# A change to a kernel

A Trainium2 kernel in raw Bass. Each change is traced through the code before it is run; then its result is given, and at the end why.

## The inputs

From the reference program:

~~~python
D_MODEL = 1024
BATCH = 1
SEQ = 512
DEPTH = 2
CHUNK = 64
HEAD_DIM = 64
ROPE_THETA = 10000.0
EPS = 1e-6
NEG = -1e30
SWA_WINDOW = 128
SWA_CHUNKS = SWA_WINDOW // CHUNK
SWA_Q_HEADS = 8
SWA_KV_HEADS = 2
SWA_GROUP = SWA_Q_HEADS // SWA_KV_HEADS
SWA_WIDTH = SWA_Q_HEADS * HEAD_DIM
SWA_KV_WIDTH = SWA_KV_HEADS * HEAD_DIM
SSM_WIDTH = 256
SSM_GROUP_CH = 16
SSM_GROUPS = SSM_WIDTH // SSM_GROUP_CH
SSM_STATE = 64
SSM_DT_MIN = 1e-3
SSM_DT_MAX = 1e-1
FOX_HEADS = 4
FOX_WIDTH = FOX_HEADS * HEAD_DIM
FOX_BLOCK = 128
MIX_WIDTH = SWA_WIDTH + SSM_WIDTH + FOX_WIDTH
D_FF = 2816
IN_SIZES = (SWA_WIDTH, SWA_KV_WIDTH, SWA_KV_WIDTH, SSM_WIDTH, FOX_WIDTH, FOX_WIDTH, FOX_WIDTH, FOX_HEADS)
IN_WIDTH = sum(IN_SIZES)
IN_SPLITS = tuple(int(s) for s in np.cumsum(IN_SIZES)[:-1])
MIX_SPLITS = (SWA_WIDTH, SWA_WIDTH + SSM_WIDTH)
kernel_name = "hymba_swa_s5_fox_macaron_trunk"
~~~

The reference program's inputs, by name, type and shape:

~~~text
x: float32 [1, 512, 1024]
norm_gains: float32 [2, 6, 1024]
ffn1_gate: float32 [2, 1024, 2816]
ffn1_up: float32 [2, 1024, 2816]
ffn1_down: float32 [2, 2816, 1024]
w_in: float32 [2, 1024, 1796]
swa_sinks: float32 [2, 8]
ssm_lambda_re: float32 [2, 16, 64]
ssm_lambda_im: float32 [2, 16, 64]
ssm_log_dt: float32 [2, 16]
ssm_b_re: float32 [2, 16, 64, 16]
ssm_b_im: float32 [2, 16, 64, 16]
ssm_c_re: float32 [2, 16, 16, 64]
ssm_c_im: float32 [2, 16, 16, 64]
ssm_d: float32 [2, 256]
ssm_glu_w: float32 [2, 256, 256]
ssm_glu_b: float32 [2, 256]
fox_f_bias: float32 [2, 4]
mix_norm_gain: float32 [2, 1024]
w_out: float32 [2, 1024, 1024]
ffn2_gate: float32 [2, 1024, 2816]
ffn2_up: float32 [2, 1024, 2816]
ffn2_down: float32 [2, 2816, 1024]
~~~

## The kernel

This version passes the check below. Parts that the changes do not touch are left out, as marked.

~~~python
from contextlib import ExitStack
import numpy as np
import concourse.bass as bass
from concourse import mybir
F32 = mybir.dt.float32
F32R = mybir.dt.float32r
BF16 = mybir.dt.bfloat16
I32 = mybir.dt.int32
ALU = mybir.AluOpType
ACT = mybir.ActivationFunctionType
AX = mybir.AxisListType
P = 128
SEQ = 512
D_MODEL = 1024
DEPTH = 2
N_MLOAD = 3
D_FF = 2816
KD = D_MODEL // P
KF = D_FF // P
KH = KF // 2
TOK = SEQ // P
HD = 64
SWA_HEADS, FOX_HEADS = 8, 4
SWA_PAIRS, FOX_PAIRS = SWA_HEADS // 2, FOX_HEADS // 2
QA0, KA0, VA0, US0, QC0, KC0, VC0, FC0, IN_W = 0, 512, 640, 768, 1024, 1280, 1536, 1792, 1796
STATES = 64
ST = 16 * STATES // P
EPS = 1e-6
NEG = -1e30
SCALE = HD ** -0.5
TRAIL = 3
LAG_N, LAG_T, LAG_PV = 2, 3, 4
PROBS = 3
GELU_C = float(np.sqrt(2.0 / np.pi))
RAW_SLOTS, SPLIT_SLOTS = 4, 2
N_GU, N_DOWN, N_IN, N_OUT = 2 * KF, 2 * KD, 16, KD
U_GU1 = 0
U_DOWN1 = U_GU1 + N_GU
U_IN = U_DOWN1 + N_DOWN
U_OUT = U_IN + N_IN
U_GU2 = U_OUT + N_OUT
U_DOWN2 = U_GU2 + N_GU
U_LAYER = U_DOWN2 + N_DOWN
assert all(u % RAW_SLOTS == 0 for u in (U_DOWN1, U_IN, U_OUT, U_GU2, U_DOWN2, U_LAYER))
COLS = [("us0", US0), ("us1", US0 + P), ("fc", IN_W - P), ("ka", KA0), ("va", VA0),
        ("qa0", QA0), ("qa1", QA0 + P), ("qa2", QA0 + 2 * P), ("qa3", QA0 + 3 * P),
        ("kc0", KC0), ("vc0", VC0), ("qc0", QC0), ("kc1", KC0 + P), ("vc1", VC0 + P), ("qc1", QC0 + P)]
TILE = {name: m for m, (name, _) in enumerate(COLS)}
N_COLS = len(COLS)
N_AHEAD = TILE["kc0"]
PER_BANK = ((N_AHEAD + 1) // 2, N_COLS - (N_AHEAD + 1) // 2)
CUM0 = 96
ITEMS = [("swa", j, None, i, list(range(max(0, i - 1), i + 1))) for j in range(SWA_PAIRS) for i in range(TOK)]
ITEMS += [("fox", h // 2, h, i, list(range(i + 1))) for h in range(FOX_HEADS) for i in range(TOK)]
N_ITEMS = len(ITEMS)
N_PAIRS = SWA_PAIRS + FOX_PAIRS
def units_of(m):
    return (m, 1) if m < TILE["fc"] else (m, 2) if m == TILE["fc"] else (m + 1, 1)
def bank_of(m):
    return (m % 2, m // 2) if m < N_AHEAD else (1, N_AHEAD // 2 + m - N_AHEAD)
def last_item(pr):
    return (pr + 1) * TOK if pr < SWA_PAIRS else SWA_PAIRS * TOK + (pr - SWA_PAIRS + 1) * 2 * TOK
K_ID, K_CAUSAL, K_SWA, K_CMASK, K_COS, K_SIN = 0, 128, 256, 512, 640, 1152
K_ALL = 1664
R_GAIN, R_MIX, R_DSKIP, R_GLUB = 0, 96, 112, 116
R_A = 120
R_LRE, R_LIM, R_LDT = 0, 16, 32
R_B = 48
def constants():
    t = np.zeros((P, K_ALL), np.float32)
    q = np.arange(P)[:, None]
    k = np.arange(P)[None, :]
    t[:, K_ID:K_ID + P] = np.eye(P, dtype=np.float32)
    t[:, K_CAUSAL:K_CAUSAL + P] = np.where(k <= q, 0.0, NEG)
# ... lines 75 to 77 left out
    inv = (np.float32(10000.0) ** (-np.arange(0, HD, 2, dtype=np.float32) / np.float32(HD))).astype(np.float32)
    ang = np.arange(SEQ, dtype=np.float32)[:, None] * inv[None, :]
    row = np.arange(P)
    t[:, K_COS:K_COS + SEQ] = np.cos(ang).T[row % 32]
    sign = np.where(row % 64 < 32, -1.0, 1.0).astype(np.float32)[:, None]
    t[:, K_SIN:K_SIN + SEQ] = np.sin(ang).T[row % 32] * sign
    return t
def build(nc, x, norm_gains, ffn1_gate, ffn1_up, ffn1_down, w_in, swa_sinks, lam_re, lam_im, log_dt,
          b_re, b_im, c_re, c_im, d_skip, glu_w, glu_b, fox_f_bias, mix_gain, w_out,
          ffn2_gate, ffn2_up, ffn2_down, const, out):
    tables = nc.dram_tensor("ssm_tables", (DEPTH * ST, P, 2, SEQ), F32, kind="Internal").ap()
    with ExitStack() as ctx:
        def sb(name, shape, dt=F32):
            return ctx.enter_context(nc.sbuf_tensor(name, shape, dt))
        def sem(name):
            return ctx.enter_context(nc.semaphore(name))
        hT = sb("hT", [P, KD, SEQ])
        xl = sb("xl", [P, KD, SEQ], F32R)
        with ExitStack() as alias:
            yF = alias.enter_context(nc.sbuf_tensor("yF", [P, KD, SEQ], F32))
# ... lines 98 to 123 left out
        with ExitStack() as inside:
            Hh = inside.enter_context(nc.sbuf_tensor("Hh", [P, KF, SEQ], F32R))
            Hl = inside.enter_context(nc.sbuf_tensor("Hl", [P, KF, SEQ], F32R))
# ... lines 127 to 129 left out
        with ExitStack() as alias:
            yM = alias.enter_context(nc.sbuf_tensor("yM", [P, KD, SEQ], F32))
# ... lines 132 to 152 left out
        ps = [ctx.enter_context(nc.psum_tensor(f"ps{b}", [P, SEQ], F32)) for b in range(8)]
        PROJ, S_BANK, PT_BANK, PV_BANK, Y_BANK = (0, 1), (2, 3), 4, 0, 5
        BU_BANK, POST_BANK, PRE_BANK = (6, 7), 6, 7
        DOWN, OUT = (4, 5), (2, 3)
        GLU_BANK = (5, 7)
        BRANCH = ((6, 0, 3, 4 * P), (5, 4, 5, 2 * P), (7, 6, 7, 2 * P))
# ... lines 159 to 241 left out
        def view2(t):
            return t.rearrange("p a b -> p (a b)")
        PRE = {"ffn1": (0, 0, 0), "mixer": (1, 1, 2), "ffn2": (2, 3, 4)}
# ... lines 245 to 260 left out
            def load(n, slot, dst, src):
                sp.wait_ge(w_split, n + 1)
                sp.sem_inc(sp_gate, 1)
                sp.dma_start(dst, src).then_inc(landed[slot], 16)
            def columns(w, l, c0):
                return w[bass.ds(l, 1), :, c0].rearrange("a (k p) f -> p (a k) f", p=P)
            def ffn_loads(l, base_gu, base_down, gate, up, down):
                with sp.Fori(0, KF // 2) as j:
                    for i in range(4):
                        load(l * U_LAYER + j * 4 + base_gu + i, i, raw[:, i, 0:KD, :],
                             columns((gate, up)[i % 2], l, bass.ds(j * (2 * P) + (i // 2) * P, P)))
                with sp.Fori(0, KD // 2) as j:
                    for i in range(4):
                        rows = slice((i % 2) * KH * P, (i % 2 + 1) * KH * P)
                        load(l * U_LAYER + j * 4 + base_down + i, i, raw[:, i, :, :],
                             down[bass.ds(l, 1), rows, bass.ds(j * (2 * P) + (i // 2) * P, P)]
                             .rearrange("a (k p) f -> p (a k) f", p=P))
# ... lines 278 to 298 left out
        def _(pe):
# ... lines 300 to 313 left out
            def three(bank, slot, kw, kx, first, last):
                pe.matmul(bank, wh[:, slot, kw, :], xh[:, kx, :], start=first, stop=False)
                pe.matmul(bank, wh[:, slot, kw, :], xl[:, kx, :], start=False, stop=False)
                return pe.matmul(bank, wl[:, slot, kw, :], xh[:, kx, :], start=False, stop=last)
            def unit_x(n, slot, bank, k0=0, nk=KD):
                pe.wait_ge(w_split, n + RAW_SLOTS + 1)
                for k in range(nk):
                    mm = three(bank, slot, k, k0 + k, k0 + k == 0, k0 + k == KD - 1)
                mm.then_inc(unit_done, 1)
            def first_two(n, banks, xn, ks, sums=None):
                def one(i, k):
                    if k == 0:
                        pe.wait_ge(w_split, n + i + RAW_SLOTS + 1)
                    mm = three(ps[banks[i]][:, :], i, k, k, k == 0, k == KD - 1)
                    if k == KD - 1:
                        mm.then_inc(unit_done, 1)
                for k in ks:
                    pe.wait_ge(x_rdy, xn * KD + k + 1)
                    one(0, k)
                    if k >= TRAIL:
                        one(1, k - TRAIL)
                    if sums is not None and k:
                        sums(k - 1)
                if ks[-1] == KD - 1:
                    if sums is not None:
                        sums(KD - 1)
                    for k in range(KD - TRAIL, KD):
                        one(1, k)
            def pre_sums(pn):
                def one(d):
                    pe.wait_ge(psq, pn * KD + d + 1)
                    pe.matmul(ps[PRE_BANK][:, :], ones[:, :], sq[:, d % 2, :],
                              start=(d == 0), stop=(d == KD - 1)).then_inc(pre_mm, 1)
                return one
            def post_norm(dn):
                pe.wait_ge(y_used, dn + KD + 2)
                pe.matmul(ps[POST_BANK][:, :], ones[:, :], acc[:, :], start=True, stop=True).then_inc(post_sum, 1)
            def ffn(l, base_gu, base_down, f_ffn, which, d_base):
                _, xi, _ = PRE[which]
                def pair(j, i0):
                    for i in range(i0, 4):
                        if i % 2 == 0:
                            pe.wait_ge(gu_free, l * (2 * KF) + j * 2 + f_ffn * KF + i // 2 + 1)
                        unit_x(l * U_LAYER + j * 4 + base_gu + i, i % 2, ps[i][:, :])
# ... lines 358 to 381 left out
            def mixer(l):
                base = l * U_LAYER + U_IN
                def project(m):
                    b, turn_ = bank_of(m)
                    pe.wait_ge(proj_free[b], l * PER_BANK[b] + turn_ + 1)
                    u0, nu = units_of(m)
                    for h in range(nu):
                        unit_x(base + u0 + h, (u0 + h) % 2, ps[PROJ[b]][:, :], h * (KD // nu), KD // nu)
                def project_half(m, half):
                    b, turn_ = bank_of(m)
                    u = units_of(m)[0]
                    if half == 0:
                        pe.wait_ge(proj_free[b], l * PER_BANK[b] + turn_ + 1)
                        pe.wait_ge(w_split, base + u + RAW_SLOTS + 1)
                    for k in range(half * (KD // 2), (half + 1) * (KD // 2)):
                        mm = three(ps[PROJ[b]][:, :], u % 2, k, k, k == 0, k == KD - 1)
                    if half:
                        mm.then_inc(unit_done, 1)
# ... lines 400 to 412 left out
                def values(v):
                    pe.wait_ge(vt_rdy, l * 3 + v + 1)
                    if v:
                        pe.wait_ge(pt_rdy, l * N_ITEMS + VALUES_AT[v] - LAG_T + 1)
                    for t in range(TOK):
                        mm = pe.transpose(ps[PT_BANK][:, t * P:(t + 1) * P], vT[:, t * P:(t + 1) * P], ident[:, :])
                    mm.then_inc(vt_mm, 1)
                def ssm_in(t):
                    pe.wait_ge(bu_free, l * ST + t + 1)
                    if t == 0:
                        pe.wait_ge(bt_rdy, l * 2 + 2)
                        pe.wait_ge(us_rdy, l * 2 + 2)
                    q = 32 * (t % 4)
                    for ri in range(2):
                        mm = pe.matmul(ps[BU_BANK[ri]][:, :], bT[q:q + 32, ri, t // 4, :], us[q:q + 32, t // 4, :],
                                       start=True, stop=True)
                    mm.then_inc(bu_mm, 1)
                def ssm_out(t):
                    pe.wait_ge(hs_rdy, l * ST + t + 1)
                    q = 32 * (t % 4)
                    bank = ps[Y_BANK]
                    if t == 4:
                        pe.wait_ge(y0_rdy, l * 2 + 1)
                    for ri in range(2):
                        mm = pe.matmul(bank[q:q + 32, :], cT[:, ri, t // 4, q:q + 32], hst[:, ri, :],
                                       start=(ri == 0), stop=(ri == 1), skip_group_check=True)
                    mm.then_inc(sy_mm, 1)
# ... lines 440 to 464 left out
                def turn(n):
# ... lines 466 to 470 left out
                    for v in range(3):
                        if n == (VALUES_AT[v] - LAG_T + 1 if v else 0):
                            pe.wait_ge(v_rdy, l * 3 + v + 1)
                    c = 0
# ... lines 475 to 501 left out
                def branch_sum(d):
                    pe.wait_ge(psq, (l * 4 + 2) * KD + d + 1)
                    bank, first, last, _ = [b for b in BRANCH if b[1] <= d <= b[2]][0]
                    if d == 0:
                        pe.wait_ge(bu_free, l * ST + ST + 1)
                    if d == 4:
                        pe.wait_ge(gl_lg, l * 2 + 1)
                    pe.matmul(ps[bank][:, :], ones[:, :], sq[:, d % 2, :], start=(d == first),
                              stop=(d == last)).then_inc(pre_mm, 1)
                def glu():
                    pe.wait_ge(gl_v, l * 4 + 2)
                    for m in range(2):
                        for k in range(2):
                            mm = pe.matmul(ps[GLU_BANK[m]][:, :], gluw[:, k, m * P:(m + 1) * P], us[:, k, :],
                                           start=(k == 0), stop=(k == 1))
                        mm.then_inc(gl_mm, 1)
# ... lines 518 to 521 left out
                for m in range(2, N_AHEAD):
                    project(m)
                    if m in SSM_IN_AHEAD:
                        ssm_in(SSM_IN_AHEAD[m])
                    if m in SSM_OUT_AHEAD:
                        ssm_out(SSM_OUT_AHEAD[m])
                    if m == TILE["va"] + 2:
                        values(0)
                for s in range(N_ITEMS + LAG_PV):
                    if s in SSM_OUT_AT:
                        ssm_out(SSM_OUT_AT[s])
                    if s in SSM_IN_AT:
                        ssm_in(SSM_IN_AT[s])
                    if s < N_ITEMS:
                        scores(s)
# ... lines 537 to 542 left out
                    if s >= LAG_PV:
                        attend(s - LAG_PV)
                    if s in VALUES_AT:
                        values(VALUES_AT.index(s))
                    if s in SUM_AT:
                        branch_sum(SUM_AT[s])
# ... lines 549 to 555 left out
                def out_four(j, i0):
                    for i in range(i0, 4):
                        pe.wait_ge(y_used, l * (3 * KD) + KD + j * 4 + i + 1)
                        unit_x(l * U_LAYER + j * 4 + U_OUT + i, i % 2, ps[OUT[i % 2]][:, :])
# ... lines 560 to 575 left out
        def _(act):
# ... lines 577 to 590 left out
            def split(n, q, slot4, slot2, nk):
                act.wait_ge(landed[slot4], q * 16 + 16)
                act.wait_ge(unit_done, n + 1)
                act.activation(wh[:, slot2, 0:nk, :], raw[:, slot4, 0:nk, :], ACT.Copy).then_inc(w_hi, 1)
            def split_first(l, base, i, nk=KD):
                split(l * U_LAYER + base + i, l * (U_LAYER // 4) + base // 4, i, i, nk)
            def root(total, width, r, lns, ln_count, done):
                act.activation(r, total, ACT.Ln, bias=eps_t[:, :], scale=1.0 / width).then_inc(lns, 1)
                act.wait_ge(lns, ln_count)
                act.activation(r, r, ACT.Exp, scale=-0.5).then_inc(done, 1)
            def post_norm(l, q, next_base=None):
                if next_base is not None:
                    split_first(l, next_base, 0)
                act.wait_ge(post_sum, l * 3 + q + 1)
                root(ps[POST_BANK][:, :], D_MODEL, rstd[:, :], ln_rdy, l * 6 + 2 * q + 2, post_r)
                if next_base is not None:
                    split_first(l, next_base, 1)
            def pre_norm(l, which, split_third):
# ... lines 609 to 620 left out
            def square_out(dn, last_unit, bank):
                act.wait_ge(unit_done, last_unit + SPLIT_SLOTS + 1)
                act.wait_ge(y_used, dn + 1)
                act.activation(sq[:, bank % 2, :], ps[bank][:, :], ACT.Square).then_inc(sq_rdy, 1)
            def ffn(l, base_gu, base_down, f_ffn, d_base):
                def sigmoid(fn):
                    g, e = sig[:, 0, :], sig[:, 1, :]
                    act.wait_ge(si_v, fn * 4 + 1)
                    act.activation(e, g, ACT.Abs).then_inc(si_a, 1)
                    act.wait_ge(si_a, fn * 4 + 1)
                    act.activation(e, e, ACT.Exp, scale=-1.0).then_inc(si_a, 1)
                    act.wait_ge(si_a, fn * 4 + 2)
                    act.activation(e, e, ACT.Ln, bias=ones[:, 0:1]).then_inc(si_a, 1)
                    act.wait_ge(si_v, fn * 4 + 2)
                    act.activation(e, e, ACT.Exp).then_inc(si_a, 1)
                def high(fn, b, f_slice):
                    act.wait_ge(h_full, fn + 1)
                    act.activation(Hh[:, f_slice, :], full[:, b:b + 1, :], ACT.Copy).then_inc(h_hi, 1)
                def pair(j, i0):
                    for i in range(i0, 4):
                        if i0 == 0 or i == 3:
                            split(l * U_LAYER + j * 4 + base_gu + i, l * (U_LAYER // 4) + j + base_gu // 4, i, i % 2, KD)
                        f = j * 2 + i // 2 - 1
                        fn = l * (2 * KF) + f_ffn * KF + f
                        if i % 2 == 0:
                            sigmoid(fn)
                        else:
                            high(fn, 1 - i // 2, bass.ds(f, 1))
# ... lines 649 to 652 left out
                def down_pair(j, peeled):
                    for i in range(4):
                        n = l * U_LAYER + j * 4 + base_down + i
                        split(n, l * (U_LAYER // 4) + j + base_down // 4, i, i % 2, KH)
                        if peeled and i == 0:
                            sigmoid(fn)
                            high(fn, 1, bass.ds(KF - 1, 1))
                        if i % 2 == 1 and not (peeled and i == 1):
                            square_out(l * (3 * KD) + d_base + j * 2 + i // 2 - 1, n - 2, DOWN[1 - i // 2])
# ... lines 662 to 665 left out
            def mixer(l):
                base = l * U_LAYER + U_IN
                def matrices():
                    act.wait_ge(bt_mm, l * 2 + 1)
                    act.activation(bT[:, :, :, :].rearrange("p a b c -> p (a b c)"), ps[2][:, :], ACT.Copy).then_inc(bt_rdy, 1)
                    act.wait_ge(bt_mm, l * 2 + 2)
                    act.activation(view2(cT[:, 0, :, :]), ps[3][:, 0:2 * P], ACT.Copy).then_inc(act_c, 1)
                    act.activation(view2(cT[:, 1, :, :]), ps[3][:, 2 * P:4 * P], ACT.Copy, scale=-1.0).then_inc(bt_rdy, 1)
                def swap(m, r):
                    act.wait_ge(unit_done, base + units_of(m)[0] + SPLIT_SLOTS + 1)
                    if r:
                        act.wait_ge(qk_rdy, l * (1 + SWA_PAIRS) + r)
                    for q in range(4):
                        o = 32 * (q ^ 1)
                        act.activation(sig[o:o + 32, 1, :], ps[PROJ[bank_of(m)[0]]][32 * q:32 * q + 32, :],
                                       ACT.Copy).then_inc(swp if q == 3 else act_c, 1)
                def values(v):
                    act.wait_ge(vt_mm, l * 3 + v + 1)
                    dst = va[:, :, :] if v == 0 else vc[:, v - 1, :, :]
                    act.activation(view2(dst), ps[PT_BANK][:, :], ACT.Copy).then_inc(v_rdy, 1)
                def forget():
                    r = slice(CUM0, P)
                    act.wait_ge(f_abs, l + 1)
                    act.activation(full[r, 0, :], full[r, 0, :], ACT.Exp, scale=-1.0).then_inc(f_e, 1)
                    act.wait_ge(f_e, l + 1)
                    act.activation(full[r, 0, :], full[r, 0, :], ACT.Ln, bias=ones[r, 0:1]).then_inc(f_ln, 1)
                def split_unit(u):
                    split(base + u, l * (U_LAYER // 4) + (U_IN + u) // 4, u % 4, u % 2,
                          KD // 2 if units_of(TILE["fc"])[0] in (u, u - 1) else KD)
# ... lines 695 to 728 left out
                def turned(n):
                    kind, j, h, i, keys = ITEMS[n]
                    g = l * N_ITEMS + n
                    act.wait_ge(pt_mm, g + 1)
                    if n >= 2:
                        act.wait_ge(pv_mm, g - 1)
                    w = len(keys) * P * (2 if kind == "swa" else 1)
                    act.activation(probT[:, n % 2, 0:w], ps[PT_BANK][:, 0:w], ACT.Copy).then_inc(pt_rdy, 1)
                def pair_out(pr):
                    act.wait_ge(pv_mm, l * N_ITEMS + last_item(pr))
                    dst = qa[:, pr, :] if pr < SWA_PAIRS else qf[:, 2 * (pr - SWA_PAIRS), :]
                    act.activation(dst, ps[PV_BANK][:, :], ACT.Copy).then_inc(o_free, 1)
# ... lines 741 to 753 left out
                def sigmoid_of(z, c, done):
                    act.activation(z, z, ACT.Exp, scale=-c).then_inc(gl_a, 1)
                    act.wait_ge(gl_a, done + 1)
                    act.activation(z, z, ACT.Ln, bias=ones[:, 0:1]).then_inc(gl_a, 1)
                    act.wait_ge(gl_a, done + 2)
                    act.activation(z, z, ACT.Exp, scale=-1.0).then_inc(gl_a, 1)
                def branch_root(b):
                    bank, _, last, width = BRANCH[b]
                    act.wait_ge(pre_mm, (l * 4 + 2) * KD + last + 1)
                    if b == 0:
                        act.wait_ge(sy_mm, l * ST + ST)
                    root(ps[bank][:, :], width, branch_r[b], br_ln, l * 3 + b + 1, br_r)
                def x_high(d):
                    act.wait_ge(x_full, l * KD + d + 1)
                    act.activation(xh[:, d, :], full[:, d % 2, :], ACT.Copy).then_inc(x_hi, 1)
                for s in range(N_ITEMS + LAG_PV):
# ... lines 770 to 773 left out
                    for pr in range(N_PAIRS):
                        if s == last_item(pr) + LAG_PV - 1:
                            pair_out(pr)
                    if s in VALUES_AT:
                        values(VALUES_AT.index(s))
                    if s - 2 in PROJECT_AT and PROJECT_AT[s - 2] + 2 < N_COLS:
                        split_unit(units_of(PROJECT_AT[s - 2] + 2)[0])
# ... lines 781 to 802 left out
                def out_four(j, i0):
                    for i in range(i0, 4):
                        n = l * U_LAYER + j * 4 + U_OUT + i
                        split(n, l * (U_LAYER // 4) + j + U_OUT // 4, i, i % 2, KD)
                        square_out(l * (3 * KD) + KD + j * 4 + i - 2, n - 2, OUT[i % 2])
# ... lines 808 to 832 left out
        def _(dve):
            V = nc.vector
            steps = [0]
            def link(ins):
                steps[0] += 1
                ins.then_inc(dve_c, 1)
                dve.wait_ge(dve_c, steps[0])
# ... lines 840 to 856 left out
            def s(i):
                return ssm[:, i, :]
            def tt(o, a, b, op):
                link(V.tensor_tensor(s(o), s(a), s(b), op))
            link(V.tensor_scalar(s(LR), ps[0][:, P + R_LRE:P + R_LRE + 16], -1e-4, None, ALU.min))
            link(V.tensor_copy(s(LI), ps[0][:, P + R_LIM:P + R_LIM + 16]))
            link(V.tensor_copy(s(LDT), ps[0][:, P + R_LDT:P + R_LDT + 16]))
            dve.sem_inc(s_ssm, 1)
            dve.wait_ge(s_small, 32)
            link(V.tensor_scalar(nsinks[:, :, :], sinks[:, :, :], -1.0, None, ALU.mult))
            dve.wait_ge(s_act0, 1)
            tt(MAG, LR, DT, ALU.mult)
            dve.sem_inc(s_ssm, 1)
            tt(TH, LI, DT, ALU.mult)
            link(V.tensor_scalar(s(KK).bitcast(I32), s(TH), 1.0 / (2 * np.pi), None, ALU.mult))
            link(V.tensor_copy(s(T1), s(KK).bitcast(I32)))
            C1 = 6.28125
# ... lines 874 to 877 left out
            PI = float(np.nextafter(np.float32(np.pi), np.float32(0)))
# ... lines 879 to 884 left out
            tt(ABI, MAG, SN, ALU.mult)
            link(V.tensor_scalar(s(ABR), s(ABR), -1.0, None, ALU.add))
            tt(T1, LR, LR, ALU.mult)
            tt(T2, LI, LI, ALU.mult)
# ... lines 889 to 900 left out
            def low(n, slot4, slot2, nk):
                dve.wait_ge(w_hi, n + 1)
                V.tensor_tensor(wl[:, slot2, 0:nk, :], raw[:, slot4, 0:nk, :],
                                wh[:, slot2, 0:nk, :].bitcast(F32), ALU.subtract).then_inc(w_split, 1)
            def low_first(l, base, i):
                low(l * U_LAYER + base + i, i, i, KD)
            def x_low(l, which, d):
                _, xi, g = PRE[which]
                dve.wait_ge(x_hi, (l * 4 + xi) * KD + d + 1)
                V.scalar_tensor_tensor(xl[:, d, :], hT[:, d, :], prm[:, bass.ds(l * 48 + g * KD + d, 1)],
                                       xh[:, d, :].bitcast(F32), ALU.mult, ALU.subtract).then_inc(x_rdy, 1)
            def out_tile(l, dn, y, d, half, bank, which, first):
                dve.wait_ge(sq_rdy, dn + 1)
                V.tensor_scalar(y, ps[bank][:, :], prm[:, bass.ds(l * 48 + which * KD + d, 1)], half,
                                ALU.mult, ALU.mult).then_inc(yv, 1)
                if first:
                    V.tensor_copy(acc[:, :], sq[:, bank % 2, :]).then_inc(y_used, 1)
                else:
                    dve.wait_ge(y_used, dn + 2)
                    V.tensor_tensor(acc[:, :], acc[:, :], sq[:, bank % 2, :], ALU.add).then_inc(y_used, 1)
            def post_norm(l, q, y, next_which=None, next_base=None):
                qn = l * 3 + q
                if next_base is not None:
                    low_first(l, next_base, 0)
                dve.wait_ge(yv, qn * KD + KD)
                dve.wait_ge(post_r, qn + 1)
                for d in range(KD + 2):
                    if d < KD:
                        V.tensor_tensor(y(d), y(d), rstd[:, :], ALU.mult).then_inc(yn, 1)
                    if 1 <= d <= KD:
                        dve.wait_ge(yn, qn * KD + d)
                        V.tensor_tensor(hT[:, d - 1, :], hT[:, d - 1, :], y(d - 1), ALU.add).then_inc(h_new, 1)
                    if d == 1 and next_base is not None:
                        low_first(l, next_base, 1)
                    if d >= 2 and next_which is not None:
                        x_low(l, next_which, d - 2)
            def ffn(l, base_gu, base_down, f_ffn, d_base, post_gain):
                def silu(fn, b, between):
                    g, e = sig[:, 0, :], sig[:, 1, :]
                    V.tensor_tensor(g, ps[2 * b][:, :], rstd[:, :], ALU.mult).then_inc(si_v, 1)
                    between()
                    dve.wait_ge(si_a, fn * 4 + 3)
                    V.scalar_tensor_tensor(e, g, 0.0, e, ALU.min, ALU.subtract).then_inc(si_v, 1)
                    dve.wait_ge(si_a, fn * 4 + 4)
                    V.tensor_tensor(e, g, e, ALU.mult).then_inc(si_v, 1)
                    dve.wait_ge(si_v, fn * 4 + 3)
                    V.tensor_tensor(e, e, rstd[:, :], ALU.mult).then_inc(si_v, 1)
                def times_up(fn, b, n_up):
                    dve.wait_ge(unit_done, n_up + SPLIT_SLOTS + 1)
                    dve.wait_ge(si_v, fn * 4 + 4)
                    V.tensor_tensor(full[:, b, :], ps[2 * b + 1][:, :], sig[:, 1, :], ALU.mult).then_inc(h_full, 1)
                    dve.wait_ge(h_full, fn + 1)
                    dve.sem_inc(gu_free, 1)
                def low_h(fn, b, f_slice):
                    dve.wait_ge(h_hi, fn + 1)
                    V.tensor_tensor(Hl[:, f_slice, :], full[:, b:b + 1, :], Hh[:, f_slice, :].bitcast(F32),
                                    ALU.subtract).then_inc(h_lo, 1)
                def pair(j, i0, first_f=False):
                    for i in range(i0, 4):
# ... lines 960 to 965 left out
                        if i % 2 == 0:
                            dve.wait_ge(unit_done, n - 2 + SPLIT_SLOTS + 1)
                            silu(fn, b, (lambda: None) if first_f else
                                 (lambda: low_h(fn - 1, 1 - b, bass.ds(f - 1, 1))))
                        else:
# ... lines 971 to 995 left out
            def mixer(l):
                base = l * U_LAYER + U_IN
                mstep = [0]
                def mlink(ins):
                    mstep[0] += 1
                    ins.then_inc(dve_c, 1)
                    dve.wait_ge(dve_c, l * M_STEPS + setup + mstep[0])
                def complete(m):
                    u0, nu = units_of(m)
                    dve.wait_ge(unit_done, base + u0 + nu - 1 + SPLIT_SLOTS + 1)
                def free(m, done, count):
                    dve.wait_ge(done, count)
                    dve.sem_inc(proj_free[bank_of(m)[0]], 1)
                def rotate(m, r, scale, outs):
                    dve.wait_ge(swp, l * (1 + SWA_PAIRS) + r + 1)
                    mlink(V.scalar_tensor_tensor(sig[:, 0, :], ps[PROJ[bank_of(m)[0]]][:, :], scale, cosr[:, 0, :],
                                                 ALU.mult, ALU.mult))
                    dve.sem_inc(proj_free[bank_of(m)[0]], 1)
                    mlink(V.scalar_tensor_tensor(sig[:, 1, :], sig[:, 1, :], scale, cosr[:, 1, :], ALU.mult, ALU.mult))
                    for dst, rows in outs[:-1]:
                        V.tensor_tensor(dst, sig[rows, 0, :], sig[rows, 1, :], ALU.add).then_inc(dve_c, 1)
                        mstep[0] += 1
                    dst, rows = outs[-1]
                    V.tensor_tensor(dst, sig[rows, 0, :], sig[rows, 1, :], ALU.add).then_inc(qk_rdy, 1)
                def ssm_input(m):
                    complete(m)
                    V.tensor_tensor(us[:, m, :], ps[PROJ[bank_of(m)[0]]][:, :], rstd[:, :], ALU.mult).then_inc(us_rdy, 1)
                    free(m, us_rdy, l * 2 + m + 1)
                def value_columns(m, v):
                    complete(m)
                    if v:
                        dve.wait_ge(vt_mm, l * 3 + v)
                    V.tensor_tensor(vT[:, :], ps[PROJ[bank_of(m)[0]]][:, :], rstd[:, :], ALU.mult).then_inc(vt_rdy, 1)
                    free(m, vt_rdy, l * 3 + v + 1)
                def fox_tile(m, order):
                    complete(m)
                    name = COLS[m][0]
                    dst, scale = (qf, SCALE) if name[0] == "q" else (kf, 1.0)
                    for a in range(2):
                        rows = slice(HD * a, HD * a + HD)
                        V.scalar_tensor_tensor(dst[0:HD, 2 * int(name[2]) + a, :], ps[PROJ[bank_of(m)[0]]][rows, :], scale,
                                               rstd[rows, :], ALU.mult, ALU.mult).then_inc(fox_rdy if a else dve_c, 1)
                    mstep[0] += 1
                    free(m, fox_rdy, l * 4 + order + 1)
                def forget(m):
                    r = slice(CUM0, P)
                    complete(m)
                    mlink(V.tensor_tensor(full[r, 1, :], ps[PROJ[bank_of(m)[0]]][r, :], rstd[r, :], ALU.mult))
                    dve.sem_inc(proj_free[bank_of(m)[0]], 1)
                    mlink(V.tensor_scalar(full[r, 1, :], full[r, 1, :], fbias[r, bass.ds(l, 1)], None, ALU.add))
                    mlink(V.tensor_scalar(full[r, 0, :], full[r, 1, :], -1.0, None, ALU.mult))
                    mlink(V.tensor_tensor(full[r, 0, :], full[r, 0, :], full[r, 1, :], ALU.max))
                    dve.sem_inc(f_abs, 1)
                    mlink(V.tensor_scalar(full[r, 1, :], full[r, 1, :], 0.0, None, ALU.min))
                def forget_sum():
                    r = slice(CUM0, P)
                    dve.wait_ge(f_ln, l + 1)
                    mlink(V.tensor_tensor(full[r, 1, :], full[r, 1, :], full[r, 0, :], ALU.subtract))
                    mlink(V.tensor_tensor_scan(full[r, 0, :], ones[r, 0:1].to_broadcast([32, SEQ]), full[r, 1, :], 0.0,
                                               ALU.mult, ALU.add))
                    mlink(V.tensor_scalar(full[r, 1, :], full[r, 0, :], -1.0, None, ALU.mult))
                    dve.sem_inc(cum_rdy, 1)
                def ssm_tile(t):
# ... lines 1059 to 1063 left out
                    C, S = tab[:, t % 2, 0, :], tab[:, t % 2, 1, :]
# ... lines 1065 to 1076 left out
                def skip(T):
                    dve.wait_ge(sy_mm, l * ST + 4 * T + 4)
                    V.scalar_tensor_tensor(us[:, T, :], us[:, T, :], prm[:, bass.ds(R_DSKIP + l * 2 + T, 1)],
                                           ps[Y_BANK][:, :], ALU.mult, ALU.add).then_inc(y0_rdy, 1)
                def maxes(n):
                    kind, j, h, i, keys = ITEMS[n]
                    b = n % PROBS
                    nk = len(keys) * P
                    dve.wait_ge(s_mm, l * N_ITEMS + n + 1)
                    if kind == "swa":
                        mlink(V.tensor_reduce(stat[:, b, 0:2],
                                              ps[S_BANK[n % 2]][:, :].rearrange("p (a k) -> p a k", a=2)[:, :, 0:nk],
                                              AX.X, ALU.max, negate=True))
                        V.tensor_tensor(stat[:, b, 0:2], stat[:, b, 0:2],
                                        nsinks[:, bass.ds(l, 1), 2 * j:2 * j + 2].rearrange("p a h -> p (a h)"),
                                        ALU.min).then_inc(s_max, 1)
                    else:
                        V.tensor_reduce(stat[:, b, 0:1], ps[S_BANK[n % 2]][:, 0:nk], AX.X, ALU.max,
                                        negate=True).then_inc(s_max, 1)
                def norms(n):
                    kind, j, h, i, keys = ITEMS[n]
                    b = n % PROBS
                    nk = len(keys) * P
                    dve.wait_ge(s_exp, l * N_ITEMS + n + 1)
                    if kind == "swa":
                        mlink(V.tensor_tensor(stat[:, b, 2:4], stat[:, b, 2:4], stat[:, b, 4:6], ALU.add))
                        mlink(V.reciprocal(stat[:, b, 2:4], stat[:, b, 2:4]))
                        V.tensor_scalar(prob[:, b, 0:nk], prob[:, b, 0:nk], stat[:, b, 2:3], None,
                                        ALU.mult).then_inc(dve_c, 1)
                        mstep[0] += 1
                        V.tensor_scalar(prob[:, b, 2 * P:2 * P + nk], prob[:, b, 2 * P:2 * P + nk],
                                        stat[:, b, 3:4], None, ALU.mult).then_inc(s_prob, 1)
                    else:
                        mlink(V.reciprocal(stat[:, b, 2:3], stat[:, b, 2:3]))
                        V.tensor_scalar(prob[:, b, 0:nk], prob[:, b, 0:nk], stat[:, b, 2:3], None,
                                        ALU.mult).then_inc(s_prob, 1)
                def x_tile(d):
                    b = 0 if d < 4 else 1 if d < 6 else 2
                    src = qa[:, d, :] if d < 4 else us[:, d - 4, :] if d < 6 else qf[:, 2 * (d - 6), :]
                    dve.wait_ge(br_r, l * 3 + b + 1)
                    if d >= 2:
                        dve.wait_ge(x_rdy, (l * 4 + 2) * KD + d - 1)
                    V.scalar_tensor_tensor(full[:, d % 2, :], src, prm[:, bass.ds(R_MIX + l * 8 + d, 1)],
                                           branch_r[b], ALU.mult, ALU.mult).then_inc(x_full, 1)
                def x_tile_low(d):
                    dve.wait_ge(x_hi, (l * 4 + 2) * KD + d + 1)
                    V.tensor_tensor(xl[:, d, :], full[:, d % 2, :], xh[:, d, :].bitcast(F32),
                                    ALU.subtract).then_inc(x_rdy, 1)
                def low_unit(u):
                    low(base + u, u % 4, u % 2, KD // 2 if units_of(TILE["fc"])[0] in (u, u - 1) else KD)
                low_unit(2)
                dve.wait_ge(pre_r, l * 3 + 2)
                dve.wait_ge(m_load[0], l * (16 * N_MLOAD) + 16 * N_MLOAD)
                rotated = 0
                for u in range(2, N_AHEAD + 3):
                    if u > 2:
                        low_unit(u)
                    if u == 2:
                        ssm_input(0)
                    if u == 3:
                        ssm_input(1)
                        for i in range(2):
                            mlink(V.tensor_tensor(cosr[:, i, :], cosr[:, i, :], rstd[:, :], ALU.mult))
                    m = u - 3
                    name = COLS[m][0] if m >= TILE["fc"] else ""
                    if name == "fc":
                        forget(m)
                    elif name == "ka":
                        dve.wait_ge(kz_zero, l + 1)
                        rotate(m, rotated, 1.0, [(kz[64 * a:64 * a + 64, 2 * kv + a, :], slice(64 * kv, 64 * kv + 64))
                                                 for kv in range(2) for a in range(2)])
                        rotated += 1
                    elif name[:2] == "qa":
                        rotate(m, rotated, SCALE, [(qa[:, int(name[2]), :], slice(0, P))])
                        rotated += 1
                    elif name == "va":
                        value_columns(m, 0)
                    if m == TILE["fc"] + 2:
                        forget_sum()
                    if u in SSM_AHEAD:
                        ssm_tile(SSM_AHEAD[u])
                u2, a2, g2 = view2(us[:, :, :]), view2(rot[:, 0:2, :]), view2(gst[:, :, :])
                for s_ in range(N_ITEMS + LAG_N):
                    if s_ < N_ITEMS:
                        maxes(s_)
                    if s_ >= LAG_N:
                        norms(s_ - LAG_N)
                    if s_ in SSM_AT:
                        ssm_tile(SSM_AT[s_])
                    if s_ - 2 in PROJECT_AT:
                        m = PROJECT_AT[s_ - 2]
                        if COLS[m][0][0] == "v":
                            value_columns(m, 1 + int(COLS[m][0][2]))
                        else:
                            fox_tile(m, [n_ for n_, _ in COLS if n_[:2] in ("kc", "qc")].index(COLS[m][0]))
                        if m + 2 < N_COLS:
                            low_unit(units_of(m + 2)[0])
                    if s_ == 7:
                        skip(0)
                    if s_ == 16:
                        skip(1)
                        dve.wait_ge(y0_rdy, l * 2 + 2)
                        mlink(V.tensor_tensor(a2, u2, u2, ALU.mult))
                        mlink(V.tensor_scalar(a2, a2, 0.044715, 1.0, ALU.mult, ALU.add))
                        mlink(V.tensor_tensor(g2, a2, u2, ALU.mult))
                        V.tensor_scalar(g2, g2, -25.0, None, ALU.max).then_inc(gl_v, 1)
                    if s_ == 17:
                        dve.wait_ge(gl_a, l * 9 + 3)
                        V.tensor_tensor(u2, u2, g2, ALU.mult).then_inc(gl_v, 1)
                    if s_ == 20:
                        dve.wait_ge(gl_mm, l * 2 + 2)
                        for m in range(2):
                            V.tensor_scalar(gst[:, m, :], ps[GLU_BANK[m]][:, :],
                                            prm[:, bass.ds(R_GLUB + l * 2 + m, 1)], -40.0,
                                            ALU.add, ALU.max).then_inc(gl_lg, 1)
                    if s_ in (21, 22):
                        m = s_ - 21
                        dve.wait_ge(gl_a, l * 9 + 6 + 3 * m)
                        V.tensor_tensor(us[:, m, :], us[:, m, :], gst[:, m, :], ALU.mult).then_inc(gl_v, 1)
                    if s_ in XLO_AT:
                        x_tile_low(XLO_AT[s_])
                    if s_ in XHI_AT:
                        x_tile(XHI_AT[s_])
                    if s_ == 31:
                        low_first(l, U_OUT, 0)
                        low_first(l, U_OUT, 1)
                x_tile(6)
                x_tile(7)
                x_tile_low(6)
                x_tile_low(7)
                def out_four(j, i0):
                    for i in range(i0, 4):
                        low(l * U_LAYER + j * 4 + U_OUT + i, i, i % 2, KD)
                        d = j * 4 + i - 2
                        out_tile(l, l * (3 * KD) + KD + d, yM[:, bass.ds(d, 1), :].rearrange("p a n -> p (a n)"), d,
                                 1.0, OUT[i % 2], 3, i0 == 2 and i == 2)
                out_four(0, 2)
                with dve.Fori(1, N_OUT // 4) as j:
                    out_four(j, 0)
                for i in (2, 3):
                    out_tile(l, l * (3 * KD) + KD + 4 + i, yM[:, 4 + i, :], 4 + i, 1.0, OUT[i % 2], 3, False)
                assert mstep[0] == M_STEPS, (mstep[0], M_STEPS)
            M_STEPS = 8 + 2 + 5 + 2 * SWA_PAIRS + 4 + 4 * SWA_PAIRS * TOK + FOX_HEADS * TOK + 3
            with dve.Fori(0, DEPTH) as l:
                low_first(l, U_GU1, 0)
                low_first(l, U_GU1, 1)
                for d in range(KD):
                    x_low(l, "ffn1", d)
                ffn(l, U_GU1, U_DOWN1, 0, 0, 1)
                post_norm(l, 0, lambda d: yF[:, d, :], "mixer", U_IN)
                mixer(l)
                post_norm(l, 1, lambda d: yM[:, d, :], "ffn2", U_GU2)
                ffn(l, U_GU2, U_DOWN2, 1, 2 * KD, 5)
                post_norm(l, 2, lambda d: yF[:, d, :])
        @block.gpsimd
        def _(pool):
            G = nc.gpsimd
            def await_(semaphore, value):
                pool.wait_ge(semaphore, value)
                pool.sem_inc(pool_gate, 1)
            (LR, LI, LDT, DT, MAG, TH, KK, RR, SN, SH, CS, ABR, ABI, T1, T2, DEN, ZR, ZI) = range(18)
            pool.memset(fbias[:, :], 0.0).then_inc(pool_c, 1)
            pool.wait_ge(pool_c, 1)
            pool.dma_start(fbias[P - FOX_HEADS:P, :], fox_f_bias.rearrange("l h -> h l"),
                           allow_slow_non_contiguous=True).then_inc(s_small, 16)
            pool.dma_start(sinks[:, :, :].rearrange("p l h -> p (l h)"),
                           swa_sinks.rearrange("l h -> (l h)").unsqueeze(0).to_broadcast([P, DEPTH * SWA_HEADS]))\
                .then_inc(s_small, 16)
            pool.wait_ge(s_ssm, 4)
            LOG1, LOG32 = 5, 4
            batch_steps = 2 + 2 * (LOG1 + LOG32)
            with pool.Fori(0, DEPTH) as l:
                n = [0]
                layer0 = l * (batch_steps + ST * 4) + 1
                def settle(ins):
                    n[0] += 1
                    ins.then_inc(pool_c, 1)
                    await_(pool_c, layer0 + n[0])
                def wide(i, w):
                    return wk[:, i, :].unsqueeze(2).to_broadcast([P, ST, w])
                def doubling(t, log):
                    G.memset(t[:, 0, :, 0:1], 1.0)
                    settle(G.memset(t[:, 1, :, 0:1], 0.0))
                    for w in [2 ** i for i in range(log)]:
                        lo, hi = slice(0, w), slice(w, 2 * w)
                        a = tabt[:, 0, 0:ST * w].rearrange("p (c w) -> p c w", w=w)
                        b = tabt[:, 1, 0:ST * w].rearrange("p (c w) -> p c w", w=w)
                        G.tensor_tensor(a, t[:, 1, :, lo], wide(1, w), ALU.mult)
                        G.tensor_tensor(b, t[:, 1, :, lo], wide(0, w), ALU.mult)
                        G.tensor_tensor(t[:, 0, :, hi], t[:, 0, :, lo], wide(0, w), ALU.mult)
                        G.tensor_tensor(t[:, 1, :, hi], t[:, 0, :, lo], wide(1, w), ALU.mult)
                        G.tensor_tensor(wk[:, 2:4, :], wk[:, 0:2, :], wk[:, 0:2, :], ALU.mult)
                        settle(G.tensor_tensor(wk[:, 4, :], wk[:, 0, :], wk[:, 1, :], ALU.mult))
# ... lines 1270 to 1280 left out
                        def fine(r):
                            return tab1[:, r, bass.ds(c, 1), :].to_broadcast([P, 8, 32])
                        def coarse(r):
                            return tab32[:, r, bass.ds(c, 1), 8 * half:8 * half + 8]\
                                .rearrange("p c a -> p (c a)").unsqueeze(2).to_broadcast([P, 8, 32])
                        def grid(t, r):
                            return t[:, r, :].rearrange("p (a b) -> p a b", b=32)
                        G.tensor_tensor(grid(tabw, 0), coarse(0), fine(0), ALU.mult)
                        G.tensor_tensor(grid(tabt, 0), coarse(1), fine(1), ALU.mult)
                        G.tensor_tensor(grid(tabw, 1), coarse(0), fine(1), ALU.mult)
                        G.tensor_tensor(grid(tabt, 1), coarse(1), fine(0), ALU.mult).then_inc(pool_c, 1)
                        k = layer0 + batch_steps + c * 4 + 2 * half
                        await_(pool_c, k + 1)
                        G.tensor_tensor(tabw[:, 0, :], tabw[:, 0, :], tabt[:, 0, :], ALU.subtract)
                        G.tensor_tensor(tabw[:, 1, :], tabw[:, 1, :], tabt[:, 1, :], ALU.add).then_inc(pool_c, 1)
                        await_(pool_c, k + 2)
                        pool.dma_start(tables[bass.ds(l * ST + c, 1), :, :, half * (SEQ // 2):(half + 1) * (SEQ // 2)]
                                       .rearrange("c p r s -> p (c r) s"), tabw[:, :, :]).then_inc(tab_st, 16)
                        await_(tab_st, l * (32 * ST) + c * 32 + half * 16 + 16)
            pool.wait_ge(s_small, 32)
            setup = 1 + DEPTH * (batch_steps + ST * 4)
            def load_table(l, t):
                pool.dma_start(tab[:, t % 2, :, :],
                               tables[bass.ds(l * ST + t, 1)].rearrange("c p r s -> p (c r) s")).then_inc(tab_ld[t % 2], 16)
            with pool.Fori(0, DEPTH) as l:
                n = [0]
                def settle(ins):
                    n[0] += 1
                    ins.then_inc(pool_c, 1)
                    await_(pool_c, l * POOL_STEPS + setup + n[0])
                await_(y_used, l * (3 * KD) + KD + 2)
                for ri, (b, c) in enumerate(((b_re, c_re), (b_im, c_im))):
                    for g in range(2):
                        pool.dma_start(bnat[64 * g:64 * g + 64, ri, :, :],
                                       b[bass.ds(l, 1)].rearrange("a (t g) s c -> g s (a t) c", g=2)[g]).then_inc(m_load[1], 16)
                    pool.dma_start(cnat[:, ri, :, :],
                                   c[bass.ds(l, 1)].rearrange("a (T g) c s -> (g c) (a T) s", T=2)).then_inc(m_load[1], 16)
                pool.dma_start(cmask[:, :], const[:, K_CMASK:K_COS]).then_inc(m_load[0], 16)
                pool.dma_start(view2(cosr[:, :, :]), const[:, K_COS:K_ALL]).then_inc(m_load[0], 16)
                pool.dma_start(gluw[:, :, :], glu_w[bass.ds(l, 1)].rearrange("a (k p) n -> p (a k) n", p=P)).then_inc(m_load[0], 16)
                load_table(l, 0)
                load_table(l, 1)
                await_(m_load[1], l * 96 + 96)
                zr = ssm[:, ZR, bass.ds(l * ST, ST)].unsqueeze(2).to_broadcast([P, ST, 16])
                zi = ssm[:, ZI, bass.ds(l * ST, ST)].unsqueeze(2).to_broadcast([P, ST, 16])
                t1 = gst[:, 0, 0:P].rearrange("p (a b) -> p a b", b=16)
                t2 = gst[:, 0, P:2 * P].rearrange("p (a b) -> p a b", b=16)
                G.memset(bbd[:, :, :, :], 0.0)
                for ri in range(2):
                    G.tensor_tensor(t1, bnat[:, ri, :, :], zr, ALU.mult)
                    settle(G.tensor_tensor(t2, bnat[:, 1 - ri, :, :], zi, ALU.mult))
                    for g in range(2):
                        r = slice(64 * g, 64 * g + 64)
                        settle(G.tensor_tensor(bbd[r, ri, :, 16 * g:16 * g + 16], t1[r], t2[r],
                                               ALU.add if ri else ALU.subtract))
                pool.sem_inc(bb_rdy, 1)
                await_(m_load[0], l * 48 + 48)
                for ri in range(2):
                    for T in range(2):
                        for g in range(2):
                            last = G.tensor_tensor(cbd[:, ri * 2 + T, g * 64:g * 64 + 64], cnat[:, ri, T, :],
                                                   cmask[:, g * 64:g * 64 + 64], ALU.mult)
                settle(last)
                pool.sem_inc(bb_rdy, 1)
                G.memset(kz[:, :, :], 0.0).then_inc(kz_zero, 1)
                await_(kz_zero, l + 1)
                G.memset(kf[HD:HD + 2, :, :], 1.0)
                settle(G.memset(qf[HD:HD + 2, :, :], 1.0))
                for t in range(ST):
                    g = l * ST + t
                    await_(sc_rdy, (g + 1) * 2)
                    if t:
                        await_(sy_mm, g)
                    C, S = tab[:, t % 2, 0, :], tab[:, t % 2, 1, :]
                    im_s, im_c = view2(tabw[:, :, :]), view2(tabt[:, :, :])
                    G.tensor_tensor(hst[:, 0, :], gst[:, 0, :], C, ALU.mult)
                    G.tensor_tensor(im_s, gst[:, 1, :], S, ALU.mult)
                    G.tensor_tensor(hst[:, 1, :], gst[:, 0, :], S, ALU.mult)
                    settle(G.tensor_tensor(im_c, gst[:, 1, :], C, ALU.mult))
                    G.tensor_tensor(hst[:, 0, :], hst[:, 0, :], im_s, ALU.subtract)
                    G.tensor_tensor(hst[:, 1, :], hst[:, 1, :], im_c, ALU.add).then_inc(hs_rdy, 1)
                    if t + 2 < ST:
                        await_(hs_rdy, g + 1)
                        load_table(l, t + 2)
                    if 1 <= t <= FOX_HEADS:
                        await_(cum_rdy, l + 1)
                        h = t - 1
                        r = P - FOX_HEADS + h
                        pool.dma_start(qf[HD:HD + 1, h, :], full[r:r + 1, 0, :]).then_inc(aug_ld, 16)
                        pool.dma_start(kf[HD + 1:HD + 2, h, :], full[r:r + 1, 1, :]).then_inc(aug_ld, 16)
                assert n[0] == POOL_STEPS
EXP_LN_SET = 6
POOL_STEPS = 2 + 4 + 2 + ST
SQUARE_AT = {12: 0, 13: 1, 16: 2, 20: 3, 22: 4, 23: 5, 28: 6}
SUM_AT = {13: 0, 14: 1, 17: 2, 21: 3, 23: 4, 24: 5, 29: 6}
PROJECT_AT = {0: 9, 4: 10, 8: 11, 12: 12, 16: 13, 19: 14}
VALUES_AT = (None, 7, 19)
SSM_IN_AHEAD, SSM_IN_AT = {2: 0, 5: 1, 8: 2}, {1: 3, 3: 4, 5: 5, 8: 6, 10: 7}
SSM_OUT_AHEAD, SSM_OUT_AT = {6: 0}, {1: 1, 3: 2, 5: 3, 8: 4, 10: 5, 12: 6, 15: 7}
SSM_AHEAD, SSM_AT = {4: 0, 7: 1, 10: 2}, {1: 3, 4: 4, 6: 5, 9: 6, 11: 7}
XHI_AT = {24: 0, 25: 1, 26: 2, 27: 3, 28: 4, 29: 5}
XLO_AT = {25: 0, 26: 1, 27: 2, 28: 3, 29: 4, 30: 5}
_INS = ["x", "norm_gains", "ffn1_gate", "ffn1_up", "ffn1_down", "w_in", "swa_sinks", "ssm_lambda_re",
        "ssm_lambda_im", "ssm_log_dt", "ssm_b_re", "ssm_b_im", "ssm_c_re", "ssm_c_im", "ssm_d", "ssm_glu_w",
        "ssm_glu_b", "fox_f_bias", "mix_norm_gain", "w_out", "ffn2_gate", "ffn2_up", "ffn2_down"]
def kernel(**inputs):
    import concourse.bacc as bacc
    from concourse.bass_utils import run_bass_kernel_spmd
    nc = bacc.Bacc("TRN2", target_bir_lowering=False, num_devices=1)
    arrays, args = {}, []
    for name in _INS:
        a = np.ascontiguousarray(inputs[name])
        arrays[f"in_{name}"] = a
        args.append(nc.dram_tensor(f"in_{name}", a.shape, mybir.dt.from_np(a.dtype), kind="ExternalInput").ap())
    arrays["const"] = constants()
    args.append(nc.dram_tensor("const", (P, K_ALL), F32, kind="ExternalInput").ap())
    args.append(nc.dram_tensor("out", (1, SEQ, D_MODEL), F32, kind="ExternalOutput").ap())
    build(nc, *args)
    r = run_bass_kernel_spmd(nc, [arrays], core_ids=[0])
    return r.results[0]["out"]
~~~

## The check

Each version is built for the chip and then run in the instruction-level simulator with its race detector on. The run must end, and the outputs must be finite and agree with the reference within bounds. A version can fail by a data race, a semaphore race, a deadlock, NaN or inf, wrong values, a read of memory that it has not written, or a refusal by the build. The simulator fills memory that was never written with NaN and refuses most reads of bytes that still belong to an earlier tile.

## Change 1, to the kernel above

~~~diff
--- before.py
+++ after.py
@@ -1171,7 +1171,7 @@
                             fox_tile(m, [n_ for n_, _ in COLS if n_[:2] in ("kc", "qc")].index(COLS[m][0]))
                         if m + 2 < N_COLS:
                             low_unit(units_of(m + 2)[0])
-                    if s_ == 7:
+                    if s_ == 5:
                         skip(0)
                     if s_ == 16:
                         skip(1)
@@ -1374,10 +1374,10 @@
 SQUARE_AT = {12: 0, 13: 1, 16: 2, 20: 3, 22: 4, 23: 5, 28: 6}
 SUM_AT = {13: 0, 14: 1, 17: 2, 21: 3, 23: 4, 24: 5, 29: 6}
 PROJECT_AT = {0: 9, 4: 10, 8: 11, 12: 12, 16: 13, 19: 14}
-VALUES_AT = (None, 7, 19)
-SSM_IN_AHEAD, SSM_IN_AT = {2: 0, 5: 1, 8: 2}, {1: 3, 3: 4, 5: 5, 8: 6, 10: 7}
-SSM_OUT_AHEAD, SSM_OUT_AT = {6: 0}, {1: 1, 3: 2, 5: 3, 8: 4, 10: 5, 12: 6, 15: 7}
-SSM_AHEAD, SSM_AT = {4: 0, 7: 1, 10: 2}, {1: 3, 4: 4, 6: 5, 9: 6, 11: 7}
+VALUES_AT = (None, 8, 20)
+SSM_IN_AHEAD, SSM_IN_AT = {2: 0, 4: 1, 7: 2}, {0: 3, 3: 4, 5: 5, 8: 6, 10: 7}
+SSM_OUT_AHEAD, SSM_OUT_AT = {5: 0, 8: 1}, {1: 2, 4: 3, 7: 4, 9: 5, 12: 6, 14: 7}
+SSM_AHEAD, SSM_AT = {4: 0, 6: 1, 9: 2}, {1: 3, 4: 4, 6: 5, 9: 6, 11: 7}
 XHI_AT = {24: 0, 25: 1, 26: 2, 27: 3, 28: 4, 29: 5}
 XLO_AT = {25: 0, 26: 1, 27: 2, 28: 3, 29: 4, 30: 5}
 _INS = ["x", "norm_gains", "ffn1_gate", "ffn1_up", "ffn1_down", "w_in", "swa_sinks", "ssm_lambda_re",
~~~

### Trace

1. Hunks in order.
 - DVE mixer loop: `skip(0)` moves from `s_ == 7` to `s_ == 5`. It touches `us[:, 0]`, Y_BANK (bank 5), `sy_mm`, `y0_rdy`.
 - `VALUES_AT`: 7, 19 become 8, 20. Touches `vT`, PT_BANK 4, `vc`, `vt_mm`, `v_rdy`, `pt_rdy`.
 - `SSM_IN_*`: in(1) at m=4, in(2) at m=7, in(3) at s=0. Banks 6, 7, `bu_free`, `bu_mm`.
 - `SSM_OUT_*`: out(0) at m=5, out(1) at m=8, then 2@1, 3@4, 4@7, 5@9, 6@12, 7@14. Bank 5, `hst`, `hs_rdy`, `sy_mm`.
 - `SSM_AHEAD`: tile 1 at u=6, tile 2 at u=9.

2. Coverage. The PE ahead loop is m=2..8 (`N_AHEAD` is 9), so keys 2, 4, 7 and 5, 8 are all reached. The DVE loop is u=2..11, so 4, 6, 9 are reached. Each of tiles 0..7 appears once, in ascending order, in all three streams. `mstep` counts are position-independent, so the M_STEPS assertion holds.

3. Does `skip(0)` at 5 get its data? It waits `sy_mm >= l*ST + 4`, which is out(3), now at PE s=4 and ahead of scores(5), which DVE already needs for `maxes(5)`. Out(3) waits `hs_rdy` 4, hence Pool tile 3, hence DVE tile 3 at s_=1. All precede s_=5, so there is no cycle.

4. Does the in-place write of `us[:, 0]` meet a late reader? Readers are in(0..3); in(3) is at s=0, before out(3) on PE. The Trainium skill says matmuls start and complete in program order, so `sy_mm` 4 covers them. Tiles 4..7 read `us[..., 1, ...]`.

5. Is bank 5 overwritten before the skip reads it? Out(4) at s=7 keeps `pe.wait_ge(y0_rdy, l * 2 + 1)`, and only skip(0) gives that first count of the layer. DVE reaches it at s_=5, not depending on PE s=7. Closed.

6. Ahead phase, PE against DVE. In(0) follows project(2), which uses units 2 and 3, split before the loop (`low_unit(2)` on DVE) and at u=3. Tile 0 runs at u=4. In(1) after project(4) waits for the preceding tile's release through `bu_free`; project(4) needs unit 5, split at u=5, and bank 0, released by `forget` at u=5. Tile 1 at u=6 then finds in(1) issuable. Project(5) needs unit 6 and the release of bank 1 by `ka`, both earlier within u=6 than tile 1. In(2) follows project(7), unit 8, split at u=8; bank 1 is released by m=5's rotate at u=8; tile 2 is at u=9. No wait points forward.

7. Pool in that phase. Tile 0 needs no `sy_mm`; out(0) at m=5 follows it. Tile 1 waits `sy_mm >= g`, i.e. out(0), and `sc_rdy` from u=6; out(1) at m=8 follows. After tile 1 Pool waits `cum_rdy`, given by `forget_sum` at u=7. Does tile 1 moving ahead of `forget_sum` block it? DVE's u=6 needs nothing from `cum_rdy`. The body of `ssm_tile` is partly left out, so its scratch is not visible there.

8. Main loop, middle and end. In(3)@0 needs tile 2 (u=9). Out(2)@1 needs Pool tile 2, which needs out(1). In(4)@3 needs tile 3 at s_=1; tile 4 at s_=4. In(5)@5, tile 5 at s_=6. Pool tile 5 needs out(4)@7; out(5)@9 precedes scores(9) and needs only tile 5. Tile 6 at s_=9 has in(6)@8; out(6)@12. Tile 7 at s_=11 has in(7)@10; out(7)@14, ahead of skip(1) at 16. `hst` reuse is held by `await_(sy_mm, g)`.

9. Is `values(1)` safe in bank 4? PE waits `pt_rdy` of 8-3+1 = 6 items, so item 5 has been copied out by ACT. The wait before item 6's turn uses n == 8-3+1 = 6, for `v_rdy` 2. Both expressions follow the table. For v=2 the figures are 18 and 18. The placement of turn on PE and turned on ACT is left out.

10. Inputs and consumers of values. `vc0` is project 10, so DVE writes `vT` at s_=6; PE transposes at s=8. `vc1` is m=13, written at s_=18 after `vt_mm` 2, read at s=20. Consumers: fox item 16 attends at s=20, after `v_rdy` 2 was awaited at turn(6); item 24 attends at s=28, after turn(18). In the ACT loop, values(1) no longer shares s=7 with pair_out(0); both still have waits on earlier PE work.

11. Later bank users: branch_sum(0) still waits `bu_free` for all tiles, and `glu` depends on skip(1) through `gl_v`. No fault was found. The riskiest access is out(4) into bank 5 at s=7, closed by the `y0_rdy` wait; the residual risk is unseen `ssm_tile` scratch. The forecast is a pass.

Verdict before the run: it passes the check (chance of passing: 90 in 100).

### Result

The version passed the check.

## Why change 1 passed

A near version deadlocked:

~~~text
DeadlockException: Deadlock detected!
simulate(): machine quiescent with 14 timeline(s) still parked — deadlock:
  Core 0: DVE waits for PE, PE waits for DVE.
  The program has branches, so an instruction said to be still to come may never run.
  Core 0: DVE is stuck at I-5894 (TensorReduce, kernel.py:1087): scores_ready (Sem170) is 6 and must be >= 7. PE I-1525 (Matmult, kernel.py:454) adds 1 on each pass of its loop, and PE is stuck in that loop at I-1666; 31 more instructions would add to it.
[cut]
~~~

From that version to this one:

~~~diff
--- before.py
+++ after.py
@@ -1172,5 +1172,5 @@
                         if m + 2 < N_COLS:
                             low_unit(units_of(m + 2)[0])
-                    if s_ == 7:
+                    if s_ == 5:
                         skip(0)
                     if s_ == 16:
@@ -1377,5 +1377,5 @@
 VALUES_AT = (None, 8, 20)
 SSM_IN_AHEAD, SSM_IN_AT = {2: 0, 4: 1, 7: 2}, {0: 3, 3: 4, 5: 5, 8: 6, 10: 7}
-SSM_OUT_AHEAD, SSM_OUT_AT = {5: 0, 8: 1}, {1: 2, 4: 3, 6: 4, 9: 5, 11: 6, 14: 7}
+SSM_OUT_AHEAD, SSM_OUT_AT = {5: 0, 8: 1}, {1: 2, 4: 3, 7: 4, 9: 5, 12: 6, 14: 7}
 SSM_AHEAD, SSM_AT = {4: 0, 6: 1, 9: 2}, {1: 3, 4: 4, 6: 5, 9: 6, 11: 7}
 XHI_AT = {24: 0, 25: 1, 26: 2, 27: 3, 28: 4, 29: 5}
~~~

The easiest place to break was the handshake over Y_BANK. On PE, `ssm_out(4)` stands before `scores(s)` and waits `pe.wait_ge(y0_rdy, l * 2 + 1)`. On DVE, `skip(0)` gives that count, but `maxes(s_)` comes first and waits for `scores(s_)`.

Here out(4) is at s=7 and `if s_ == 5:` places skip(0) behind `maxes(5)`. PE has issued scores(5) and out(3) before s=7, so DVE reaches skip(0) without anything from PE's s=7.

The near version had `6: 4` with `if s_ == 7:`. PE waited at s=6, before scores(6), for skip(0); DVE waited in `maxes(6)` for scores(6). The message fits exactly: `scores_ready (Sem170) is 6 and must be >= 7`, that is scores 0 to 5 done, DVE in the TensorReduce of `maxes`. It does not print PE's wait at I-1666; likely that is `y0_rdy`.

The deciding rule comes from the code order: skip(0)'s step must be smaller than out(4)'s. The starting kernel had 7 and 8. Moving out(4) to 7 alone would give 7 against 7 and the same cycle (not run), so the skip move is the essential hunk.

On a chip. No chip run of this version is shown, and a pass in the simulator leaves that open.

The trace in hindsight. The forecast was right. Steps 3 and 5 decided it: step 3 shows skip(0) at 5 needs only out(3) at s=4, and step 5 that it does not depend on PE s=7, which is the cycle the near version fell into. The pass settles, in the simulator, the doubts in steps 7 and 9, which rested on left-out lines: `ssm_tile`'s scratch when tile 1 moves ahead of `forget_sum`, and the placement of turn and turned around `values(1)`. Step 11 rightly singled out out(4) into bank 5, though it framed the `y0_rdy` wait as protection of the access; the near run shows that the same wait is where the schedule could hang.

To carry over. When a step table of one engine is shifted, check for each wait inside a step that the other engine's signalling step comes before it needs anything the waiting engine issues after that wait; here skip(0)'s step must be below out(4)'s.
